# A change to a kernel

A Trainium2 kernel in Tile. Each change is traced through the code before it is run; then its result is given, and at the end why.

## The inputs

From the reference program:

~~~python
D_MODEL = 1024
BATCH = 1
SEQ = 512
DEPTH = 1
CHUNK = 64
EPS = 1e-6
POOL_WINDOWS = (2, 4, 8, 16)
POOL_WIDTH = D_MODEL
POOL_GROUP = POOL_WIDTH // len(POOL_WINDOWS)
LRU_WIDTH = D_MODEL
LRU_BLOCKS = 16
LRU_BLOCK = LRU_WIDTH // LRU_BLOCKS
CONV_WIDTH = 4
LRU_C = 8.0
SB_HEADS = 8
SB_HEAD_DIM = 128
SB_WIDTH = SB_HEADS * SB_HEAD_DIM
Q_BLOCK = 128
N_BRANCH = 3
IN_COLS = POOL_WIDTH + LRU_WIDTH + 3 * SB_WIDTH + N_BRANCH * D_MODEL
D_FF = ((8 * D_MODEL + 3 * 256 - 1) // (3 * 256)) * 256
kernel_name = "hybrid_pool_rglru_stickbreak_block"
_drawn_inputs = setup_inputs
def setup_inputs(seed: int = 0) -> dict:
    key = jax.random.key(seed)
    ks = jax.random.split(key, 24)
    f32 = jnp.float32
    nrm = lambda k, shape, s: jax.random.normal(k, shape, f32) * s
    u = jax.random.uniform(ks[13], (DEPTH, LRU_WIDTH), f32, minval=0.9, maxval=0.999)
    p = u ** (1.0 / LRU_C)
    lru_lambda = jnp.log(p) - jnp.log1p(-p)
    return {
        "x": nrm(ks[0], (BATCH, SEQ, D_MODEL), 1.0),
        "norm_mix": 1.0 + nrm(ks[1], (DEPTH, D_MODEL), 0.02),
        "w_in": nrm(ks[2], (DEPTH, D_MODEL, IN_COLS), D_MODEL ** -0.5),
        "b_gate": nrm(ks[3], (DEPTH, N_BRANCH * D_MODEL), 0.01),
        "w_pool": nrm(ks[4], (DEPTH, len(POOL_WINDOWS), POOL_GROUP, POOL_GROUP), POOL_GROUP ** -0.5),
        "pool_scale": 1.0 + nrm(ks[5], (DEPTH, POOL_WIDTH), 0.1),
        "conv_w": nrm(ks[6], (DEPTH, CONV_WIDTH, LRU_WIDTH), CONV_WIDTH ** -0.5),
        "conv_b": nrm(ks[7], (DEPTH, LRU_WIDTH), 0.01),
        "w_rg": nrm(ks[8], (DEPTH, LRU_BLOCKS, LRU_BLOCK, LRU_BLOCK), LRU_BLOCK ** -0.5),
        "b_rg": nrm(ks[9], (DEPTH, LRU_WIDTH), 0.01),
        "w_ig": nrm(ks[10], (DEPTH, LRU_BLOCKS, LRU_BLOCK, LRU_BLOCK), LRU_BLOCK ** -0.5),
        "b_ig": nrm(ks[11], (DEPTH, LRU_WIDTH), 0.01),
        "lru_lambda": lru_lambda,
        "q_norm": 1.0 + nrm(ks[14], (DEPTH, SB_HEAD_DIM), 0.02),
        "k_norm": 1.0 + nrm(ks[15], (DEPTH, SB_HEAD_DIM), 0.02),
        "w_branch": nrm(ks[16], (DEPTH, N_BRANCH, D_MODEL, D_MODEL), D_MODEL ** -0.5),
        "w_out": nrm(ks[17], (DEPTH, D_MODEL, D_MODEL), D_MODEL ** -0.5),
        "norm_ffn": 1.0 + nrm(ks[18], (DEPTH, D_MODEL), 0.02),
        "w_ffn_gate": nrm(ks[19], (DEPTH, D_MODEL, D_FF), D_MODEL ** -0.5),
        "w_ffn_up": nrm(ks[20], (DEPTH, D_MODEL, D_FF), D_MODEL ** -0.5),
        "w_ffn_down": nrm(ks[21], (DEPTH, D_FF, D_MODEL), D_FF ** -0.5),
    }
def setup_inputs(seed=0):
    import zlib
    import numpy as np
    out = dict(_drawn_inputs(seed))
    spreads = {}
    factors = {'norm_mix': 3.849,
     'b_gate': 8.0,
     'b_rg': 56.405,
     'b_ig': 48.043,
     'q_norm': 8.0,
     'k_norm': 8.0,
     'norm_ffn': 4.571,
     'conv_b': 6.204}
    for name, (base, spread) in spreads.items():
        noise = np.random.default_rng([zlib.crc32(name.encode()), seed]).standard_normal(out[name].shape)
        drawn = base * np.exp(spread * noise) if base else spread * noise
        out[name] = __import__('jax').numpy.asarray(drawn.astype(out[name].dtype))
    for name, factor in factors.items():
        out[name] = (out[name] * factor).astype(out[name].dtype)
    return out
~~~

## The kernel

This version passes the check below. Lines that stand in the diff are not repeated here, as marked.

~~~python
from contextlib import ExitStack
import concourse.bass as bass
import concourse.tile as tile
from concourse import mybir
from concourse.masks import make_identity
from concourse._compat import with_exitstack
F32 = mybir.dt.float32
F32R = mybir.dt.float32r
BF16 = mybir.dt.bfloat16
AF = mybir.ActivationFunctionType
ALU = mybir.AluOpType
AX = mybir.AxisListType
PSUM = bass.MemoryType.PSUM
P = 128
S = 512
D = 1024
KT = D // P
NS = S // P
DFF = 2816
NF = DFF // P
EPS = 1e-6
HD = 128
QSCALE = float(HD) ** -0.5
NEG = -1.0e30
VEC_SIZES = [
    ("norm_mix", 8), ("b_gate", 24), ("pool_scale", 8), ("conv_w", 32), ("conv_b", 8),
    ("b_rg", 8), ("b_ig", 8), ("lru_lambda", 8), ("q_norm", 1), ("k_norm", 1), ("norm_ffn", 8),
]
VOFF = {}
_o = 0
for _n, _s in VEC_SIZES:
# ... lines 32 to 39 stand in the diff
def layer_kernel(ctx: ExitStack, tc: tile.TileContext, x, xt, vecs, w_in, w_pool, w_rg, w_ig,
                 w_branch, w_out, w_fg, w_fu, w_fd, out):
    nc = tc.nc
    act = nc.scalar.activation
    dve = nc.vector
    cst = ctx.enter_context(tc.tile_pool(name="cst", bufs=1))
    wp = ctx.enter_context(tc.tile_pool(name="wp", bufs=3))
    mp = ctx.enter_context(tc.tile_pool(name="mp", bufs=8))
    specs = []
    def cols(ap, k0, nk, c0, nc_):
        return ap[k0 * P:(k0 + nk) * P, c0:c0 + nc_].rearrange("(k p) c -> p k c", p=P)
    def add_chunk256(key, ap, c0):
        specs.append((key + (0,), cols(ap, 0, 4, c0, 256), 4, 256))
# ... lines 53 to 59 stand in the diff
        add_chunk256(("br", br, c), w_branch[br], c * 256)
    def add_pool(g):
        add_chunk256(("pool", g), w_in, g * 256)
    def add_lru(c):
        add_chunk256(("lru", c), w_in, 1024 + c * 256)
    add_pool(0)
    add_pool(1)
    add_gate(0, 0)
    add_pool(2)
    add_gate(0, 1)
    add_pool(3)
    add_gate(0, 2)
    add_lru(0)
    add_branch(0, 0)
    add_gate(0, 3)
    for c in range(1, 4):
# ... lines 76 to 92 stand in the diff
    for c in range(4):
        add_chunk256(("out", c), w_out, c * 256)
    for c in range(NF // 2):
        add_chunk256(("fg", c), w_fg, c * 256)
        add_chunk256(("fu", c), w_fu, c * 256)
    for e in range(2):
        for k in range(NF // 2):
            specs.append((("fd", e, k), cols(w_fd, 2 * k, 2, e * 512, 512), 2, 512))
    ready = {}
    state = {"i": 0}
    def load_split(src, shape, name, hl_alloc, dma_only=False):
        raw = wp.tile(shape, F32, tag="raw", name="raw" + name)
        nc.sync.dma_start(raw, src)
        hi, lo = hl_alloc(name)
        def split():
            act(hi, raw, AF.Copy)
            dve.tensor_tensor(lo, raw, hi.bitcast(F32), ALU.subtract)
        if dma_only:
            return hi, lo, split
        split()
        return hi, lo
    def emit_next():
        i = state["i"]
        if i >= len(specs):
            return
        key, src, a, b = specs[i]
        state["i"] = i + 1
        if i == 0:
            hi = wp.tile([P, a, b], F32R, tag="whi", name="whi0")
            lo = wp.tile([P, a, b], F32R, tag="wlo", name="wlo0")
            raw = wp.tile([P, a, b], F32, tag="raw", name="raw0")
            state["first"] = lambda c: (
                nc.sync.dma_start(raw[:, c, :], src[:, c, :]),
                act(hi[:, c, :], raw[:, c, :], AF.Copy),
                dve.tensor_tensor(lo[:, c, :], raw[:, c, :], hi[:, c, :].bitcast(F32), ALU.subtract))
            ready[key] = hi, lo
            return
        ready[key] = load_split(src, [P, a, b], str(i), lambda n: (
            wp.tile([P, a, b], F32R, tag="whi", name="whi" + n),
            wp.tile([P, a, b], F32R, tag="wlo", name="wlo" + n)))
    def weights(*key):
        while key not in ready:
            emit_next()
        while len(ready) < 3 and state["i"] < len(specs):
            emit_next()
        return ready.pop(key)
    def mm3(ps, lh, ll, rh, rl, start, stop):
        nc.tensor.matmul(ps, lh, rh, start=start, stop=False)
        nc.tensor.matmul(ps, lh, rl, start=False, stop=False)
        nc.tensor.matmul(ps, ll, rh, start=False, stop=stop)
    vt = cst.tile([P, NV], F32, tag="vt", name="vt")
    nc.sync.dma_start(vt, vecs)
    def vcol(name, i=0):
        o = VOFF[name] + i
        return vt[:, o:o + 1]
    idn = cst.tile([P, P], F32, tag="idn", name="idn")
    make_identity(nc, idn)
    ones = cst.tile([P, P], F32, tag="ones", name="ones")
    nc.gpsimd.memset(ones, 1.0)
    def use_log_exp():
        if state.get("act") != "log_exp":
            tc.keep_in_program_order(nc.scalar.preload_act_table_set("natural_log_exp_and_others"))
            state["act"] = "log_exp"
    def rsqrt(y, ms, n, sfx):
        t = cst.tile([P, n], F32, tag="rsq" + sfx, name="rsq" + sfx)
        use_log_exp()
        act(t, ms, AF.Ln)
        act(t, t, AF.Exp, scale=-0.5)
        dve.tensor_tensor(y, t, t, ALU.mult)
        dve.tensor_tensor(y, y, ms, ALU.mult)
# ... lines 163 to 170 stand in the diff
        return slot(name, F32R)
    def split_hl(src, nm):
        h = slot_r(nm + "h")
        l = slot_r(nm + "l")
        act(h, src, AF.Copy)
        dve.tensor_tensor(l, src, h.bitcast(F32), ALU.subtract)
        return h, l
    bg = []
    def tick(n=1):
        for _ in range(n):
            if bg:
                bg.pop(0)()
    def chan_chunk(key, rhs, nticks=0, pool=pmm):
        pss = [pool.tile([P, S], F32, tag="mm", name="ps_" + "_".join(map(str, key)) + f"_{j}")
               for j in range(2)]
        for half in range(2):
            wh, wl = weights(*key, half)
            for j in range(2):
                for kk in range(4):
                    k = 4 * half + kk
                    cs = slice(j * P, (j + 1) * P)
                    mm3(pss[j], wh[:, kk, cs], wl[:, kk, cs], rhs[k][0], rhs[k][1],
                        k == 0, k == KT - 1)
                tick(nticks)
        return pss
    def merge(br, c, pss, gts):
        for j in range(2):
            if br == 0:
                m = mp.tile([P, S], F32, tag="m", name=f"m{c}{j}")
                dve.tensor_tensor(m, pss[j], gts[j], ALU.mult)
                merged.append(m)
            else:
                m = merged[2 * c + j]
                dve.tensor_tensor(gts[j], pss[j], gts[j], ALU.mult)
# ... lines 205 to 217 stand in the diff
        ht = []
        def make_h(k):
            hh = slot_r(f"hh{k}")
            hl = slot_r(f"hl{k}")
            gcol = vcol("norm_mix", k)
            act(hh, xts[k], AF.Copy, scale=gcol)
            dve.scalar_tensor_tensor(hl, xts[k], gcol, hh.bitcast(F32), ALU.mult, ALU.subtract)
            ht.append((hh, hl))
        emit_next()
        for k in range(4):
            if k % 2 == 0:
                state["first"](slice(k, k + 2))
            load_xt(k)
            make_h(k)
        emit_next()
        for k in range(4, KT):
            load_xt(k)
            make_h(k)
        emit_next()
        idb = cst.tile([P, P], BF16, tag="idb", name="idb")
        make_identity(nc, idb)
        mask = cst.tile([P, P], BF16, tag="mask", name="mask")
        nc.gpsimd.memset(mask, 0.0)
        nc.gpsimd.affine_select(out=mask, in_=mask, compare_op=ALU.is_gt, fill=NEG, base=0,
                                pattern=[[-1, P]], channel_multiplier=1)
        invpos = cst.tile([P, 16], F32, tag="invpos", name="invpos")
        for i in range(16):
            nc.gpsimd.memset(invpos[:, i:i + 1], 1.0 / (i + 1))
        wth = [ap1.tile([P, w], F32R, tag=f"wth{i}", name=f"wth{i}") for i, w in enumerate(WTW)]
        wtl = [ap1.tile([P, w], F32R, tag=f"wtl{i}", name=f"wtl{i}") for i, w in enumerate(WTW)]
        nc.gpsimd.memset(wth[2][:, 0:P].bitcast(F32), 0.0)
        nc.gpsimd.memset(wtl[2][:, 0:P].bitcast(F32), 0.0)
        rx16 = cst.tile([P, 16], F32, tag="rx16", name="rx16")
        rx2 = cst.tile([P, 16], F32, tag="rx2", name="rx2")
        rx = cst.tile([P, NS], F32, tag="rx", name="rx")
        rb = ap1.tile([P, S], F32, tag="rb", name="rb")
        def input_rms():
            ssq = cst.tile([P, NS, 2], F32, tag="ssqa", name="ssqa")
            ms = cst.tile([P, NS], F32, tag="msa", name="msa")
            for n, t in enumerate(staging("xs")):
                sj, ej = divmod(n, 2)
                nc.sync.dma_start(t, x[sj * P:(sj + 1) * P, ej * 512:(ej + 1) * 512])
                act(t, t, AF.Square, accum_out=ssq[:, sj, ej:ej + 1])
            dve.tensor_tensor(ms, ssq[:, :, 0], ssq[:, :, 1], ALU.add)
            dve.tensor_scalar(ms, ms, 1.0 / D, EPS, ALU.mult, ALU.add)
            rsqrt(rx, ms, NS, "a")
            bg[0:0] = [lambda: None, rms_broadcast]
        def rms_broadcast():
            ps = paux.tile([P, S], F32, tag="aux", name="rbps")
            for s in range(NS):
                dg = slot(f"dg{s}")
# ... lines 269 to 277 stand in the diff
        dve.tensor_scalar(qg, vcol("q_norm"), QSCALE, None, ALU.mult)
        lam = vt[:, VOFF["lru_lambda"]:VOFF["lru_lambda"] + 8]
        lt = [cst.tile([P, 8], F32, tag=f"lt{i}", name=f"lt{i}") for i in range(5)]
        nlam, eb, ex, s2, acc = lt
        dve.tensor_scalar(nlam, lam, -1.0, None, ALU.mult)
        dve.tensor_tensor(ex, nlam, lam, ALU.min)
        nc.gpsimd.memset(eb, 2.718281828459045)
        nc.gpsimd.tensor_tensor(ex, eb, ex, ALU.pow)
        dve.tensor_scalar(s2, ex, 2.0, None, ALU.add)
        dve.reciprocal(s2, s2)
        dve.tensor_tensor(ex, ex, s2, ALU.mult)
        dve.tensor_tensor(s2, ex, ex, ALU.mult)
        dve.tensor_scalar(acc, s2, 1.0 / 17, 1.0 / 15, ALU.mult, ALU.add)
        for n in (13, 11, 9, 7, 5, 3, 1):
            dve.tensor_tensor(acc, acc, s2, ALU.mult)
            dve.tensor_scalar(acc, acc, 1.0 / n, None, ALU.add)
        dve.tensor_tensor(acc, acc, ex, ALU.mult)
        dve.tensor_scalar(nlam, nlam, 0.0, 0.5, ALU.max, ALU.mult)
        dve.tensor_tensor(acc, acc, nlam, ALU.add)
        cpos = cst.tile([P, 8], F32, tag="cpos", name="cpos")
# ... lines 298 to 317 stand in the diff
        pool_w = {}
# ... lines 319 to 326 stand in the diff
        def evac_u(ps, name):
            u = slot(name)
            act(u, ps, AF.Copy)
            return u
        def pool_mean(g, j, u):
            w = 2 << g
            dve.tensor_tensor(u, u, rb, ALU.mult)
            prev, sh = u, 1
            while sh < w:
                nxt = slot(f"pw{g}{j}{sh}")
                dve.tensor_copy(nxt[:, 0:sh], prev[:, 0:sh])
                dve.tensor_tensor(nxt[:, sh:], prev[:, sh:], prev[:, 0:S - sh], ALU.add)
                prev = nxt
                sh *= 2
            dve.scalar_tensor_tensor(prev[:, 0:w - 1], prev[:, 0:w - 1], float(w),
                                     invpos[:, 0:w - 1], ALU.mult, ALU.mult)
            dve.scalar_tensor_tensor(u, prev, 1.0 / w, u, ALU.mult, ALU.subtract)
            ph = slot_r(f"ph{g}{j}")
            pl = slot_r(f"pl{g}{j}")
            act(ph, u, AF.Copy)
            dve.tensor_tensor(pl, u, ph.bitcast(F32), ALU.subtract)
            pool_p.setdefault(g, []).append((ph, pl))
        def pool_back(g, j):
            wh, wl = pool_w[g // 2]
            hl = pool_p[g]
            ps = paux.tile([P, S], F32, tag="aux", name=f"pps{g}{j}")
            for kk in range(2):
                k = 2 * (g % 2) + kk
                cs = slice(j * P, (j + 1) * P)
                mm3(ps, wh[:, k, cs], wl[:, k, cs], hl[kk][0], hl[kk][1], kk == 0, kk == 1)
            yh = slot_r(f"yph{g}{j}")
            yl = slot_r(f"ypl{g}{j}")
            sc = vcol("pool_scale", 2 * g + j)
            act(yh, ps, AF.Copy, scale=sc)
            dve.scalar_tensor_tensor(yl, ps, sc, yh.bitcast(F32), ALU.mult, ALU.subtract)
            ypool.append((yh, yl))
        def queue_pool_back(g):
            for j in range(2):
                bg.append(lambda j=j: pool_back(g, j))
            if g == 1:
                bg.append(lambda: load_pool_weights(1))
        def pool_chunk(g):
            pss = chan_chunk(("pool", g), ht, 1)
            us = [evac_u(pss[j], f"up{g}{j}") for j in range(2)]
            for j in range(2):
                bg.append(lambda j=j, u=us[j]: pool_mean(g, j, u))
            if g > 0:
                queue_pool_back(g - 1)
        def gate_evac(br, c, pss):
            gts = []
            for j in range(2):
                gt = slot(f"gt{br}{c}{j}")
                dve.tensor_tensor(gt, pss[j], rb, ALU.mult)
                state["act"] = "sigmoid"
                act(gt, gt, AF.Sigmoid, bias=vcol("b_gate", 8 * br + 2 * c + j))
                gts.append(gt)
            return gts
        lw = []
        def load_lru_weights():
            for nm, src in (("r", w_rg), ("i", w_ig)):
                raw = wp.tile([P, 8, P], F32, tag="raw", name="rawl" + nm)
                nc.gpsimd.memset(raw, 0.0)
                bd = src.rearrange("(t two) i j -> two i t j", two=2)
# ... lines 390 to 397 stand in the diff
        lru = {}
        def lru_conv(ct, u):
            dve.tensor_tensor(u, u, rb, ALU.mult)
            xc = slot(f"xc{ct}")
            dve.tensor_scalar(xc, u, vcol("conv_w", 24 + ct), vcol("conv_b", ct), ALU.mult, ALU.add)
            for d in range(1, 4):
                dve.scalar_tensor_tensor(xc[:, d:], u[:, 0:S - d], vcol("conv_w", 8 * (3 - d) + ct),
                                         xc[:, d:], ALU.mult, ALU.add)
            xh = slot_r(f"xch{ct}")
            xl = slot_r(f"xcl{ct}")
            act(xh, xc, AF.Copy)
            dve.tensor_tensor(xl, xc, xh.bitcast(F32), ALU.subtract)
            lru[ct] = [xc, xh, xl]
        def lru_gates(ct):
            xc, xh, xl = lru[ct]
            res = []
            for (hi, lo), bn, nm in ((lw[0], "b_rg", "r"), (lw[1], "b_ig", "i")):
                ps = paux.tile([P, S], F32, tag="aux", name=f"lg{nm}{ct}")
                mm3(ps, hi[:, ct, :], lo[:, ct, :], xh, xl, True, True)
                t = slot(f"lt{nm}{ct}")
                act(t, ps, AF.Sigmoid, bias=vcol(bn, ct))
                res.append(t)
            r, ig = res
            dve.tensor_tensor(ig, ig, xc, ALU.mult)
            lru[ct] = [r, ig]
        def lru_tanh(cts):
            state["act"] = "lru"
            for ct in cts:
                t = slot(f"th{ct}")
                act(t, lru[ct][0], AF.Tanh, scale=cpos[:, ct:ct + 1])
                lru[ct].append(t)
        def lru_exp(cts):
            for ct in cts:
                r = lru[ct][0]
                act(r, r, AF.Exp, scale=cneg[:, ct:ct + 1])
        def lru_sqrt(cts):
            for ct in cts:
                s_ = slot(f"sq{ct}")
                act(s_, lru[ct][2], AF.Sqrt)
                lru[ct].append(s_)
        ylru = {}
        def lru_scan(ct):
            e, ix, t, s_ = lru.pop(ct)
            dve.scalar_tensor_tensor(t, e, 1.0, t, ALU.add, ALU.mult)
            dve.tensor_scalar(t, t, -1.0, 1.0, ALU.mult, ALU.add)
            dve.scalar_tensor_tensor(s_, t, 1.0, s_, ALU.add, ALU.mult)
            dve.tensor_tensor(s_, s_, ix, ALU.mult)
            h = slot(f"h{ct}")
            dve.tensor_tensor_scan(h, t, s_, 0.0, ALU.mult, ALU.add)
            ylru[ct] = h
        lru_late = []
        def lru_chunk(c):
            pss = chan_chunk(("lru", c), ht, 1)
            cts = (2 * c, 2 * c + 1)
            for j in range(2):
                u = evac_u(pss[j], f"lu{c}{j}")
                bg.append(lambda ct=cts[j], u=u: lru_conv(ct, u))
            bg.extend(lru_late)
            lru_late[:] = [lambda ct=ct: lru_scan(ct) for ct in cts]
            bg.extend([lambda ct=ct: lru_gates(ct) for ct in cts])
            bg.extend([lambda f=f: f(cts) for f in (lru_tanh, lru_exp, lru_sqrt)])
        g0 = {}
        def gate0(c):
            g0[c] = gate_evac(0, c, chan_chunk(("gate", 0, c), ht, 1))
        def branch0(c):
            merge(0, c, chan_chunk(("br", 0, c), ypool, 1), g0.pop(c))
        pool_chunk(0)
        load_pool_weights(0)
        input_rms()
        pool_chunk(1)
        gate0(0)
        pool_chunk(2)
        gate0(1)
        pool_chunk(3)
        queue_pool_back(3)
        bg.append(load_lru_weights)
        gate0(2)
        lru_chunk(0)
        branch0(0)
        gate0(3)
        for c in range(1, 4):
            lru_chunk(c)
            branch0(c)
        bg.extend(lru_late)
# ... lines 482 to 547 stand in the diff
                act(A, A, AF.Exp, scale=-1.0)
                act(A, A, AF.Ln, bias=1.0)
                dve.scalar_tensor_tensor(A, zz, 0.0, A, ALU.max, ALU.add)
                for t, c0, n in ZSEG.values():
                    if t == a:
                        seg = A[:, c0:c0 + n][:, ::-1]
                        dve.tensor_tensor_scan(seg, ones[:, 0:1].to_broadcast([P, n]), seg, 0.0,
                                               ALU.mult, ALU.add)
# ... lines 556 to 562 stand in the diff
                for n, (c0, blocks) in enumerate(((0, [(i, 0) for i in range(4)]),
                                                  (0, [(i, 1) for i in range(1, 4)]),
                                                  (P, [(3, 3), (2, 2), (3, 2)]))):
                    pt = paux.tile([P, S], F32, tag="aux", name=f"pw{h}_{n}")
                    for m, (i, k) in enumerate(blocks):
                        a, zc, _ = ZSEG[i]
                        zc += k * P
                        nc.tensor.transpose(pt[:, m * P:(m + 1) * P], st["A", a][:, zc:zc + P], idn)
                    w = len(blocks) * P
                    act(wth[n][:, c0:c0 + w], pt[:, 0:w], AF.Copy)
                    dve.tensor_tensor(wtl[n][:, c0:c0 + w], pt[:, 0:w],
                                      wth[n][:, c0:c0 + w].bitcast(F32), ALU.subtract)
            def yout():
# ... lines 576 to 615 stand in the diff
        merge(2, c, chan_chunk(("br", 2, c), ysb_hl), g2[c])
# ... lines 617 to 625 stand in the diff
        act(onesr, ones, AF.Copy)
        sqsum = hp.tile([P, S], F32, tag="sqsum", name="sqsum", bufs=1)
        x1 = []
        h2 = []
        for c in range(4):
            xr = []
            for j in range(2):
                t = scratch(f"xr{c}{j}")
                nc.sync.dma_start(t, xt[(2 * c + j) * P:(2 * c + j + 1) * P, :])
                xr.append(t)
            pss = chan_chunk(("out", c), mt)
            for j in range(2):
                k = 2 * c + j
                t = mp.tile([P, S], F32, tag="m", name=f"x1{k}")
# ... lines 640 to 646 stand in the diff
                h2.append((hh, hl))
                if k == 0:
                    act(sqsum, t, AF.Square)
                else:
                    sq = scratch(f"sq2{k}")
                    act(sq, t, AF.Square)
                    dve.tensor_tensor(sqsum, sqsum, sq, ALU.add)
        rb2 = hp.tile([P, S], F32, tag="rb2", name="rb2", bufs=1)
        def rms2():
            sh = slot_r("sqh")
            sl = slot_r("sql")
            act(sh, sqsum, AF.Copy)
            dve.tensor_tensor(sl, sqsum, sh.bitcast(F32), ALU.subtract)
            ps = pp.tile([P, S], F32, tag="mm", name="ps_rms2")
            nc.tensor.matmul(ps, onesr, sh, start=True, stop=False)
            nc.tensor.matmul(ps, onesr, sl, start=False, stop=True)
            ms = scratch("ms2")
            t = scratch("rst2")
            dve.tensor_scalar(ms, ps, 1.0 / D, EPS, ALU.mult, ALU.add)
            tc.keep_in_program_order(nc.scalar.preload_act_table_set("natural_log_exp_and_others"))
            act(t, ms, AF.Ln)
            act(t, t, AF.Exp, scale=-0.5)
            dve.tensor_tensor(rb2, t, t, ALU.mult)
            dve.tensor_tensor(rb2, rb2, ms, ALU.mult)
            dve.tensor_scalar(rb2, rb2, -0.5, 1.5, ALU.mult, ALU.add)
            dve.tensor_tensor(rb2, rb2, t, ALU.mult)
        acts = []
        bg.extend([lambda: None, rms2])
        for c in range(NF // 2):
            pg = chan_chunk(("fg", c), h2, 1)
            pu = chan_chunk(("fu", c), h2, 0, pp)
            for j in range(2):
                sg = scratch(f"sg{c}{j}")
                dve.tensor_tensor(sg, pg[j], rb2, ALU.mult)
                act(sg, sg, AF.Silu)
# ... lines 682 to 688 stand in the diff
                for j in range(4):
                    cs = slice(j * P, (j + 1) * P)
                    for kk in range(2):
                        k = 2 * kc + kk
                        mm3(pss[j], wh[:, kk, cs], wl[:, kk, cs], acts[k][0], acts[k][1],
                            k == 0, k == NF - 1)
            for j in range(4):
                c = 4 * e + j
                o = scratch(f"o{c}")
                dve.tensor_tensor(o, pss[j], rb2, ALU.mult)
                dve.tensor_tensor(o, o, x1[c], ALU.add)
                nc.sync.dma_start(out[c * P:(c + 1) * P, :], o)
_INS = ["x", "xt", "vecs", "w_in", "w_pool", "w_rg", "w_ig", "w_branch", "w_out",
        "w_ffn_gate", "w_ffn_up", "w_ffn_down"]
def kernel(**inputs):
    import numpy as _np
    import concourse.bacc as _bacc
    import concourse.tile as _tile
    from concourse import mybir as _mybir
    from concourse.bass_utils import run_bass_kernel_spmd as _run
    nc = _bacc.Bacc("TRN2", target_bir_lowering=False, num_devices=1)
    lay = {n: inputs[n][0] for n in _INS if n not in ("xt", "vecs")}
    lay["xt"] = inputs["x"][0].T
    lay["vecs"] = _np.concatenate([inputs[n].reshape(-1, P) for n, _ in VEC_SIZES]).T
    arrays, args = {}, []
    for name in _INS:
        a = _np.ascontiguousarray(lay[name])
        arrays[f"in_{name}_dram"] = a
        args.append(nc.dram_tensor(f"in_{name}_dram", a.shape, _mybir.dt.from_np(a.dtype),
                                   kind="ExternalInput").ap())
    o = nc.dram_tensor("out_0_dram", (D, S), F32, kind="ExternalOutput").ap()
    with _tile.TileContext(nc) as tc:
        layer_kernel(tc, *args, o)
    r = _run(nc, [arrays], core_ids=[0])
    return _np.ascontiguousarray(r.results[0]["out_0_dram"].T)[None]
~~~

## The check

Each version is built for the chip and then run in the instruction-level simulator with its race detector on. The run must end, and the outputs must be finite and agree with the reference within bounds. A version can fail by a data race, a semaphore race, a deadlock, NaN or inf, wrong values, a read of memory that it has not written, or a refusal by the build. The simulator fills memory that was never written with NaN and refuses most reads of bytes that still belong to an earlier tile. Tile gives a tile its slot at its first write; tiles of one tag take their slots in the order in which the code first writes them, while other ready work may be reordered; a deadlock over slots is found when the kernel is built. The race detector takes semaphore waits and drains, with what follows from them, as order. Queue order serves between TensorE's matmuls and transposes, except in the row-tile case below; on another engine it does not order a compute instruction's write after an earlier compute instruction's read, whatever the distance. It also counts as data races, when nothing orders them, two engines on one PSUM bank and 32-partition quadrant, reads included; two matmuls from different row tiles of one tiling mode into one bank and quadrant; and two Pool instructions in which different Q7 cores both read or both write the same 16 partitions, the cores being counted from each operand's start partition. A wait on an engine's compute instruction covers its earlier compute instructions. Most reads of SBUF or PSUM bytes last written under another tensor's name are refused, padding included.

## Change 1, to the kernel above

~~~diff
--- before.py
+++ after.py
@@ -32,8 +32,9 @@
     VOFF[_n] = _o
     _o += _s
 NV = _o
-ZSEG = {3: (0, 0, 512), 0: (1, 0, 128), 2: (1, 128, 384), 1: (1, 512, 256)}
-ZW = (512, 768)
+ZSEG = {3: (0, 0, 512), 0: (1, 0, 128), 2: (1, 128, 384), 1: (2, 0, 256)}
+ZORDER = ((3,), (0, 2), (1,))
+ZW = (512, 512, 256)
 WTSEG = {0: (0, 0, 0), 1: (1, 0, 1), 3: (2, 0, 2), 2: (2, 256, 2)}
 WTW = (512, 384, 512)
 @with_exitstack
@@ -53,7 +54,9 @@
         specs.append((key + (1,), cols(ap, 4, 4, c0, 256), 4, 256))
     def add_qkv(g):
         for t in range(3):
-            add_chunk256(("qkv", g, t), w_in, 2048 + t * 1024 + g * 256)
+            for kp in range(4):
+                specs.append((("qkv", g, t, kp),
+                              cols(w_in, 2 * kp, 2, 2048 + t * 1024 + g * 512, 512), 2, 512))
     def add_gate(br, c):
         add_chunk256(("gate", br, c), w_in, 5120 + br * 1024 + c * 256)
     def add_branch(br, c):
@@ -76,17 +79,13 @@
         add_lru(c)
         add_branch(0, c)
     add_qkv(0)
-    for c in range(2):
+    for c in range(3):
         add_gate(1, c)
         add_branch(1, c)
     add_qkv(1)
-    for c in range(2, 4):
-        add_gate(1, c)
-        add_branch(1, c)
-    add_qkv(2)
-    add_gate(2, 0)
-    add_qkv(3)
-    for c in range(1, 4):
+    add_gate(1, 3)
+    add_branch(1, 3)
+    for c in range(4):
         add_gate(2, c)
     for c in range(4):
         add_branch(2, c)
@@ -163,8 +162,8 @@
         dve.tensor_scalar(y, y, -0.5, 1.5, ALU.mult, ALU.add)
         dve.tensor_tensor(y, y, t, ALU.mult)
     merged = []
-    sp = ctx.enter_context(tc.tile_pool(name="sp", bufs=52))
-    pmm = ctx.enter_context(tc.tile_pool(name="pmm", bufs=3, space=PSUM))
+    sp = ctx.enter_context(tc.tile_pool(name="sp", bufs=56))
+    pmm = ctx.enter_context(tc.tile_pool(name="pmm", bufs=4, space=PSUM))
     def slot(name, dt=F32):
         return sp.tile([P, S], dt, tag="s", name=name)
     def slot_r(name):
@@ -205,13 +204,11 @@
                 dve.tensor_tensor(m, m, gts[j], ALU.add)
     with ExitStack() as mix:
         ap1 = mix.enter_context(tc.tile_pool(name="ap1", bufs=1))
-        pz = mix.enter_context(tc.tile_pool(name="pz", bufs=1, space=PSUM))
+        pz = mix.enter_context(tc.tile_pool(name="pz", bufs=2, space=PSUM))
         paux = mix.enter_context(tc.tile_pool(name="paux", bufs=2, space=PSUM))
         def staging(nm):
-            a = ap1.tile([P, 4, S], F32, tag="qk", name=nm, bufs=1)
-            return [a[:, k, :] for k in range(4)] + [
-                ap1.tile([P, S], F32, tag=t, name=f"{nm}{t}{i}", bufs=2)
-                for t in ("A0", "A1") for i in range(2)]
+            ab = [ap1.tile([P, 4, S], F32, tag=t, name=nm + t) for t in ("q", "k")]
+            return [ab[k // 4][:, k % 4, :] for k in range(KT)]
         xts = staging("xt")
         def load_xt(k):
             nc.sync.dma_start(xts[k], xt[k * P:(k + 1) * P, :])
@@ -269,9 +266,8 @@
                 dve.tensor_scalar(dg[:, 0:P], idn, rx[:, s:s + 1], None, ALU.mult)
                 nc.tensor.matmul(ps[:, s * P:(s + 1) * P], ones, dg[:, 0:P], start=True, stop=True)
             dve.tensor_copy(rb, ps)
-            for t in range(2):
-                for j in range(2):
-                    dve.tensor_copy(rx16.rearrange("p (t s j) -> p t s j", t=2, j=2)[:, t, :, j], rx)
+            for j in range(4):
+                dve.tensor_copy(rx16.rearrange("p (s j) -> p s j", j=4)[:, :, j], rx)
             dve.tensor_tensor(rx2, rx16, rx16, ALU.mult)
             dve.tensor_scalar(rx2, rx2, 1.0 / HD, None, ALU.mult)
         qg = cst.tile([P, 1], F32, tag="qg", name="qg")
@@ -298,20 +294,19 @@
         cneg = cst.tile([P, 8], F32, tag="cneg", name="cneg")
         dve.tensor_scalar(cpos, acc, 8.0, None, ALU.mult)
         dve.tensor_scalar(cneg, acc, -16.0, None, ALU.mult)
-        def tok_chunk(key, nticks=0):
-            pss = [pmm.tile([P, 2, 256], F32, tag="mm", name="ps_" + "_".join(map(str, key)) + f"_{j}")
-                   for j in range(2)]
-            for half in range(2):
-                wh, wl = weights(*key, half)
-                for h in range(2):
-                    for s in (2 * h, 2 * h + 1):
-                        ts_ = slice(s * P, (s + 1) * P)
-                        for kk in range(4):
-                            k = 4 * half + kk
-                            mm3(pss[h][:, s % 2, :], ht[k][0][:, ts_], ht[k][1][:, ts_],
-                                wh[:, kk, :], wl[:, kk, :], k == 0 and s % 2 == 0,
-                                k == KT - 1 and s % 2 == 1)
-                    tick(nticks)
+        def tok_chunk(key):
+            pss = [pmm.tile([P, S], F32, tag="mm", name="ps_" + "_".join(map(str, key)) + f"_{j}")
+                   for j in range(NS)]
+            for kp in range(4):
+                wh, wl = weights(*key, kp)
+                for s in range(NS):
+                    ts_ = slice(s * P, (s + 1) * P)
+                    for kk in range(2):
+                        k = 2 * kp + kk
+                        mm3(pss[s], ht[k][0][:, ts_], ht[k][1][:, ts_], wh[:, kk, :], wl[:, kk, :],
+                            k == 0, k == KT - 1)
+                    if s % 2 == 1:
+                        tick()
             return pss
         ypool = []
         pool_p = {}
@@ -319,8 +314,8 @@
         def load_pool_weights(h):
             raw = wp.tile([P, 4, 256], F32, tag="raw", name=f"rawp{h}")
             nc.sync.dma_start(raw, w_pool[2 * h:2 * h + 2].rearrange("g (k p) c -> p (g k) c", p=P))
-            hi = ap1.tile([P, 4, 256], F32R, tag="lhr", name=f"wph{h}", bufs=1)
-            lo = ap1.tile([P, 4, 256], F32R, tag="llr", name=f"wpl{h}", bufs=1)
+            hl = ap1.tile([P, 2, 4, 256], F32R, tag="q", name=f"wphl{h}")
+            hi, lo = hl[:, 0], hl[:, 1]
             act(hi, raw, AF.Copy)
             dve.tensor_tensor(lo, raw, hi.bitcast(F32), ALU.subtract)
             pool_w[h] = (hi, lo)
@@ -390,8 +385,8 @@
                 for two in range(2):
                     q = slice(64 * two, 64 * two + 64)
                     nc.sync.dma_start(raw[q, :, q], bd[two])
-                hi = ap1.tile([P, 8, P], F32R, tag="lh" + nm, name="lh" + nm)
-                lo = ap1.tile([P, 8, P], F32R, tag="ll" + nm, name="ll" + nm)
+                hl = ap1.tile([P, 2, 8, P], F32R, tag={"r": "q", "i": "k"}[nm], name="lw" + nm)
+                hi, lo = hl[:, 0], hl[:, 1]
                 act(hi, raw, AF.Copy)
                 dve.tensor_tensor(lo, raw, hi.bitcast(F32), ALU.subtract)
                 lw.append((hi, lo))
@@ -482,66 +477,64 @@
         ysb = {}
         ysb_hl = {}
         def qkv_group(g):
-            nticks = 1
-            qk = ap1.tile([P, 2, NS, 256], F32, tag="qk", name=f"qk{g}", bufs=1)
-            ssq = ap1.tile([P, 16], F32, tag="assq", name=f"assq{g}", bufs=2)
-            rs = ap1.tile([P, 16], F32, tag="ars", name=f"ars{g}", bufs=2)
-            for t in range(2):
-                pss = tok_chunk(("qkv", g, t), nticks)
-                for h in range(2):
-                    act(qk[:, t, 2 * h:2 * h + 2, :], pss[h], AF.Copy)
-                    sq = slot(f"sq{g}{t}{h}")
-                    act(sq, qk[:, t, 2 * h:2 * h + 2, :].rearrange("p a b -> p (a b)"), AF.Square)
-                    dve.tensor_reduce(ssq[:, 8 * t + 4 * h:8 * t + 4 * h + 4],
+            qk, rss = [], []
+            for t, tag in ((0, "q"), (1, "k")):
+                tile_ = ap1.tile([P, NS, 512], F32, tag=tag, name=f"{tag}{g}")
+                ssq = ap1.tile([P, 16], F32, tag="assq", name=f"assq{g}{t}", bufs=2)
+                rs = ap1.tile([P, 16], F32, tag="ars", name=f"ars{g}{t}", bufs=4)
+                pss = tok_chunk(("qkv", g, t))
+                for s in range(NS):
+                    act(tile_[:, s, :], pss[s], AF.Copy)
+                    sq = slot(f"sq{g}{t}{s}")
+                    act(sq, tile_[:, s, :], AF.Square)
+                    dve.tensor_reduce(ssq[:, 4 * s:4 * s + 4],
                                       sq.rearrange("p (a b) -> p a b", b=HD), AX.X, ALU.add)
-            dve.tensor_tensor(ssq, ssq, rx2, ALU.mult)
-            dve.tensor_scalar(ssq, ssq, EPS, None, ALU.add)
-            rsqrt(rs, ssq, 16, f"q{g}")
-            dve.tensor_tensor(rs, rs, rx16, ALU.mult)
+                dve.tensor_tensor(ssq, ssq, rx2, ALU.mult)
+                dve.tensor_scalar(ssq, ssq, EPS, None, ALU.add)
+                rsqrt(rs, ssq, 16, f"q{g}{t}")
+                dve.tensor_tensor(rs, rs, rx16, ALU.mult)
+                qk.append(tile_)
+                rss.append(rs)
             v = []
-            queue_attention(g, qk, v, rs)
-            pss = tok_chunk(("qkv", g, 2), nticks)
-            for h in range(2):
-                vh = slot_r(f"v{g}{h}h")
-                vl = slot_r(f"v{g}{h}l")
-                for i in range(2):
-                    act(vh[:, 256 * i:256 * i + 256], pss[h][:, i, :], AF.Copy,
-                        scale=rx[:, 2 * h + i:2 * h + i + 1])
-                for i in range(2):
-                    c = slice(256 * i, 256 * i + 256)
-                    dve.scalar_tensor_tensor(vl[:, c], pss[h][:, i, :], rx[:, 2 * h + i:2 * h + i + 1],
-                                             vh[:, c].bitcast(F32), ALU.mult, ALU.subtract)
+            queue_attention(g, qk, v, rss)
+            pss = tok_chunk(("qkv", g, 2))
+            for s in range(NS):
+                vh = slot_r(f"v{g}{s}h")
+                vl = slot_r(f"v{g}{s}l")
+                rc = rx[:, s:s + 1]
+                act(vh, pss[s], AF.Copy, scale=rc)
+                dve.scalar_tensor_tensor(vl, pss[s], rc, vh.bitcast(F32), ALU.mult, ALU.subtract)
                 v.append((vh, vl))
-        def head_tasks(g, j, qk, v, rs):
-            h = 2 * g + j
+        def head_tasks(g, j, qk, v, rss):
+            h = 4 * g + j
+            hd = slice(j * HD, (j + 1) * HD)
             st = {}
             def scale():
                 for t in range(2):
-                    blk = qk[:, t, :, j * HD:(j + 1) * HD]
-                    r = rs.rearrange("p (t s j) -> p t s j", t=2, j=2)[:, t, :, j:j + 1]
+                    blk = qk[t][:, :, hd]
+                    r = rss[t].rearrange("p (s j) -> p s j", j=4)[:, :, j:j + 1]
                     dve.tensor_tensor(blk, blk, r.to_broadcast([P, NS, HD]), ALU.mult)
             def trans():
                 for t, gcol in ((0, qg), (1, vcol("k_norm"))):
                     pt = paux.tile([P, S], F32, tag="aux", name=f"pq{h}{t}")
                     for s in range(NS):
-                        nc.tensor.transpose(pt[:, s * P:(s + 1) * P],
-                                            qk[:, t, s, j * HD:(j + 1) * HD], idn)
+                        nc.tensor.transpose(pt[:, s * P:(s + 1) * P], qk[t][:, s, hd], idn)
                     a = slot_r(f"qkh{h}{t}")
                     b = slot_r(f"qkl{h}{t}")
                     act(a, pt, AF.Copy, scale=gcol)
                     dve.scalar_tensor_tensor(b, pt, gcol, a.bitcast(F32), ALU.mult, ALU.subtract)
                     st[t] = (a, b)
             def scores(a):
-                z = pz.tile([P, 512 * (a + 1)], F32, tag=f"z{a}", name=f"z{h}_{a}")
+                z = pz.tile([P, S], F32, tag="z", name=f"z{h}_{a}")
                 qh, ql = st[0]
                 kh, kl = st[1]
-                for i in ((3,), (0, 2, 1))[a]:
+                for i in ZORDER[a]:
                     _, c0, n = ZSEG[i]
                     ii = slice(i * P, (i + 1) * P)
                     w = max(n, 256)
                     mm3(z[:, c0:c0 + w], qh[:, ii], ql[:, ii], kh[:, 0:w], kl[:, 0:w], True, False)
                     nc.tensor.matmul(z[:, c0 + n - P:c0 + n], idb, mask, start=False, stop=True)
-                A = ap1.tile([P, ZW[a]], F32, tag=f"A{a}", name=f"A{h}_{a}", bufs=2)
+                A = ap1.tile([P, S], F32, tag="A", name=f"A{h}_{a}", bufs=5)[:, 0:ZW[a]]
                 zz = z[:, 0:ZW[a]]
                 act(A, zz, AF.Abs)
                 use_log_exp()
@@ -556,7 +549,7 @@
                 dve.tensor_tensor(A, zz, A, ALU.subtract)
                 st["A", a] = A
             def expw():
-                for a in range(2):
+                for a in range(3):
                     A = st["A", a]
                     act(A, A, AF.Exp)
             def wtrans():
@@ -576,40 +569,41 @@
                 ps = paux.tile([P, S], F32, tag="aux", name=f"py{h}")
                 for n, k in enumerate((0, 1, 2, 3)):
                     t, c0, q0 = WTSEG[k]
-                    vh, vl = v[k // 2]
-                    vs = slice((k % 2) * 256 + j * HD, (k % 2) * 256 + (j + 1) * HD)
+                    vh, vl = v[k]
                     ws = slice(c0, c0 + (4 - q0) * P)
-                    mm3(ps[:, q0 * P:], vh[:, vs], vl[:, vs], wth[t][:, ws], wtl[t][:, ws],
+                    mm3(ps[:, q0 * P:], vh[:, hd], vl[:, hd], wth[t][:, ws], wtl[t][:, ws],
                         n == 0, n == 3)
-                if g < 2:
+                if g == 0:
                     y = slot(f"ysb{h}")
                     dve.tensor_copy(y, ps)
                     ysb[h] = y
                 else:
                     ysb_hl[h] = split_hl(ps, f"ys{h}")
-            return scale, trans, lambda: scores(0), lambda: scores(1), expw, wtrans, yout
+            return (scale, trans, lambda: scores(0), lambda: scores(1), lambda: scores(2), expw,
+                    wtrans, yout)
         def queue_attention(g, *qkv):
-            a, b = head_tasks(g, 0, *qkv), head_tasks(g, 1, *qkv)
-            nop = lambda: None
-            bg.extend([nop, a[0], b[0], a[1], a[2], a[3], b[1], a[4], b[2], a[5], b[3], a[6],
-                       nop, b[4], nop, b[5], nop, b[6]])
+            at = (0, 1, 2, 3, 4, 6, 7, 9)
+            period = 6
+            todo = {}
+            for j in range(4):
+                for p, f in zip(at, head_tasks(g, j, *qkv)):
+                    todo.setdefault(period * j + p, []).append(f)
+            bg.append(lambda: None)
+            for p in range(max(todo) + 1):
+                bg.append(lambda fs=todo.get(p, ()): [f() for f in fs])
         def gate_branch(br, cs):
             for c in cs:
                 gts = gate_evac(br, c, chan_chunk(("gate", br, c), ht, 1))
                 merge(br, c, chan_chunk(("br", br, c), ylru_hl, 1), gts)
         qkv_group(0)
         ylru_hl = [split_hl(ylru.pop(ct), f"yl{ct}") for ct in range(KT)]
-        gate_branch(1, (0, 1))
+        gate_branch(1, (0, 1, 2))
         qkv_group(1)
-        gate_branch(1, (2, 3))
-        qkv_group(2)
-        def gate2(c, n=1):
-            return gate_evac(2, c, chan_chunk(("gate", 2, c), ht, n))
-        g2 = [gate2(0)]
+        gate_branch(1, (3,))
+        g2 = [gate_evac(2, c, chan_chunk(("gate", 2, c), ht, 1)) for c in range(3)]
         for h in range(4):
             bg.append(lambda h=h: ysb_hl.update({h: split_hl(ysb.pop(h), f"ys{h}")}))
-        qkv_group(3)
-        g2 += [gate2(1), gate2(2, 2), gate2(3, 2)]
+        g2.append(gate_evac(2, 3, chan_chunk(("gate", 2, 3), ht, 2)))
         tick(len(bg))
     mt = []
     for c in range(4):
@@ -617,9 +611,9 @@
         for j in range(2):
             mt.append(split_hl(merged[2 * c + j], f"mt{c}{j}"))
     with ExitStack() as ffn:
-        hp = ffn.enter_context(tc.tile_pool(name="hp", bufs=16))
+        hp = ffn.enter_context(tc.tile_pool(name="hp", bufs=8))
         tp = ffn.enter_context(tc.tile_pool(name="tp", bufs=6))
-        pp = ffn.enter_context(tc.tile_pool(name="pp", bufs=5, space=PSUM))
+        pp = ffn.enter_context(tc.tile_pool(name="pp", bufs=4, space=PSUM))
         def scratch(name):
             return tp.tile([P, S], F32, tag="t", name=name)
         onesr = cst.tile([P, P], F32R, tag="onesr", name="onesr")
@@ -640,7 +634,7 @@
                 dve.tensor_tensor(t, pss[j], xr[j], ALU.add)
                 x1.append(t)
                 gcol = vcol("norm_ffn", k)
-                hh = hp.tile([P, S], F32R, tag="h", name=f"h2h{k}")
+                hh = slot_r(f"h2h{k}")
                 hl = hp.tile([P, S], F32R, tag="h", name=f"h2l{k}")
                 act(hh, t, AF.Copy, scale=gcol)
                 dve.scalar_tensor_tensor(hl, t, gcol, hh.bitcast(F32), ALU.mult, ALU.subtract)
@@ -682,7 +676,7 @@
                 dve.tensor_tensor(sg, sg, pu[j], ALU.mult)
                 acts.append(split_hl(sg, f"a{c}{j}"))
         for e in range(2):
-            pss = [(pmm if e == 1 and j < 3 else pp).tile([P, S], F32, tag="mm", name=f"pd{e}{j}")
+            pss = [(pmm if e == 1 else pp).tile([P, S], F32, tag="mm", name=f"pd{e}{j}")
                    for j in range(4)]
             for kc in range(NF // 2):
                 wh, wl = weights("fd", e, kc)
~~~

### Trace

1. Hunks in order.
 - ZSEG/ZORDER/ZW: score segment 1 moves to a third tile (widths 512, 512, 256).
 - `add_qkv`: 4 specs of [P, 2, 512] per (g, t); spec order becomes two groups.
 - Pools: `sp` 52 to 56, `pmm` 3 to 4 banks, `pz` to one tag with 2 bufs.
 - `staging`: eight blocks now come from two [P, 4, S] tiles, tags "q" and "k", in `ap1` (bufs=1).
 - `rx16` layout; `tok_chunk` uses four PSUM tiles and 8 ticks.
 - `load_pool_weights`: tile [P, 2, 4, 256], tag "q". `load_lru_weights`: tags "q" and "k".
 - `qkv_group`, `head_tasks`, `queue_attention`: four heads per group, A tag "A" with 5 bufs.
 - FFN: `hp` 16 to 8, `h2h` moves to `sp`, `pp` 5 to 4.

2. PSUM total. Mix phase: `pmm` 4 + `pz` 2 + `paux` 2 = 8 banks. FFN phase: `pmm` 4 + `pp` 4 = 8. Both fit the eight 2 KiB banks per partition.

3. SBUF in bytes per partition.
 - `cst`, visible tiles padded to 32: 480 + 512 + 512 + 256 + 256 + 3·64 + 32 (rx) + 32 + 32 + 32 (ssqa, msa, rsqa) + 32 (qg) + 160 + 64 + 256 (four rsq tags) + 512 = 3360.
 - `wp`: 3·3·4096 = 36864. `mp`: 16384. `sp`: 56·2048 = 114688.
 - `ap1`: q, k 16384; wth, wtl 11264; rb 2048; A 10240; assq 128; ars 256; sum 40320.
 - Total 211616. The earlier version's FFN phase is 3360 + 36864 + 16384 + 106496 + 49152 = 212256, which was accepted. The new mix total is lower and is under about 208 KiB. The new FFN phase is 3360 + 36864 + 16384 + 114688 + 32768 = 204064. Space closes.

4. Score banks. For a=1, segment 0 writes z[0:256] with start=True, then the mask accumulates on z[0:128]. Segment 2 then starts on z[128:512], clearing the bank's bits. Does that harm segment 0? The Trainium skill's PSUM page says that `first_mm` clears bits and not data, and segment 0 is already finished. Its mask at 384:512 accumulates on set bits. For a=2, z[0:256] is written and `zz` reads 256 columns. Nothing unwritten is read.

5. Weight keys. `weights("qkv", g, t, kp)` matches `("qkv", g, t, kp)`, and each piece has rows 2kp and 2kp+1 and 512 columns. The use order of qkv(0), gate/branch(1, 0..2), qkv(1), gate/branch(1, 3), gate 2 equals the spec order. `rx16` is now (s j) with j=4, matching `ssq[:, 4 * s:4 * s + 4]` and the `rss` view. Closed.

6. Tag "q" has one slot. Its writers in code order must be listed:
 - `staging("xt")`: the q tile holds blocks 0 to 3, read by `make_h(0..3)`; free after those.
 - `pool_chunk(0)` runs. Its bg entries `pool_mean(0, 0)` and `pool_mean(0, 1)` are queued and not yet issued.
 - `load_pool_weights(0)` runs: `act(hi, raw, AF.Copy)` first-writes `wphl0`, tag "q".
 - `input_rms()` runs: `staging("xs")` makes a second staging pair, and `nc.sync.dma_start(t, x[...])` for n=0 first-writes `xsq`, tag "q".

7. Can `xsq` take the slot? It needs the release of `wphl0`, which follows its last reader. Its last readers are `pool_back(g, j)` through `wh, wl = pool_w[g // 2]` for g = 0 and 1. Trace of bg: `input_rms` puts `[nop, rms_broadcast]` in front of the two means, giving 4 entries. `pool_chunk(1)` ticks 4 and empties it, then queues two means and `pool_back(0, 0)`, `pool_back(0, 1)`. These run in `gate0(0)`. `pool_chunk(2)` queues `pool_back(1, 0)` and `pool_back(1, 1)` after its two means. Every `pool_back` reader of `wphl0` is therefore later in the code than the first write of `xsq`.

8. Could scheduling let those readers go first, so that `wphl0` is released before `xsq` is written? `pool_back(0, j)` multiplies by `hl[kk]`, which is `ph, pl` from `pool_mean`. That begins with `dve.tensor_tensor(u, u, rb, ALU.mult)`. `rb` is written by `dve.tensor_copy(rb, ps)` in `rms_broadcast`, from `dg`, which scales `idn` by `rx[:, s:s + 1]`. `rx` comes from `rsqrt(rx, ms, NS, "a")`, and `ms` from `ssq`, which is the `accum_out` of the Square over the xs blocks, the first four of which lie in `xsq`.
 So `xsq` slot -> release of `wphl0` -> `pool_back` -> `pool_mean` -> `rb` -> `rx` -> `ssq` -> `xsq` write. This is a closed cycle through true data dependences, so reordering does not break it.

9. Could `xsq` take the slot before `wphl0`? Tiles of one tag are first written in code order, and the calls stand as `pool_chunk(0)`, `load_pool_weights(0)`, `input_rms()`, in a stretch that no hunk alters. Before the change the pool weights had tags "lhr" and "llr" while staging used "qk", "A0" and "A1", so no slot was shared. The change puts both on "q" with `bufs=1`. The finding stands.

10. Remaining "q"/"k" uses. `load_pool_weights(1)` is queued behind `pool_back(1, ...)`, so its order is sound. `load_lru_weights` is queued behind `pool_back(3, ...)`, also sound. Before `qkv_group(0)` bg holds 9 entries: 7 left after `branch0(3)` plus two scans. The last `lru_gates` are issued in the 8 ticks of the q chunk, before the q tile's first write. The weights' tag sharing is sound there.

11. Attention queue. It has 1 + 28 = 29 entries. The v chunk ticks 8: nop and p = 0 to 6. `yout` of head 0 is at p = 9, after `v` is filled. 21 entries remain, and three gate/branch pairs give 24 ticks, so group 0 ends before group 1. A tiles: head j's `wtrans` is at 6j+7 and head j+1's first scores at 6j+8, so three are live of 5. In `sp`, ht 16, ylru_hl 16, v 8, ysb up to 4, qk 4 and gates 2 to 4 stay under 56.

12. Group 1: 21 entries, minus 8 and 12 gives 1, plus four splits gives 5, and the last gate chunk ticks 8. All `ysb_hl` entries exist before branch 2. No second fault is found.

13. Ranking. The only fault is the cycle of steps 7 and 8. It is independent of schedule, and the builder's slot allocation meets it before any simulation. No operand rule or space limit is seen to refuse the kernel before it. The forecast is a deadlock over the single "q" slot between `wphl0` and the xs staging tile, found at build.

Verdict before the run: it deadlocks (chance of passing: 3 in 100).

### Result

The version deadlocked.

~~~text
DeadlockException: Deadlock detected!
Tile xsq_294 (needed by I-296, InstDMACopy from kernel.py::256) is waiting for a slot of tag 'q' of pool 'ap1' (bufs=1); all of that tag's slots are held by wphl0_289.
Tile ps_pool_2_0_544 (needed by I-552, InstMatmult from kernel.py::139) is waiting for a slot of tag 'mm' of pool 'pmm' (bufs=4); all of that tag's slots are held by ps_gate_0_0_0_428, ps_gate_0_0_1_429, ps_pool_1_0_322, ps_pool_1_1_323.
Tile whi9_578 (needed by I-580, InstActivation from kernel.py::107) is waiting for a slot of tag 'whi' of pool 'wp' (bufs=3); all of that tag's slots are held by whi6_432, whi7_488, whi8_548.
Tile raw12_734 (needed by I-735, InstDMACopy from kernel.py::104) is waiting for a slot of tag 'raw' of pool 'wp' (bufs=3); all of that tag's slots are held by raw10_612, raw11_674, raw9_576.
If the tiles on a line above must be live at the same time, raise bufs= for their tag or give some of them another tag.
  line 714, in kernel: with _tile.TileContext(nc) as tc:
~~~

## Trying a fix

Steps 6 to 8 found this fault: xsq_294, needed by I-296, waits for the single "q" slot of `ap1`, held by wphl0_289. The pmm, whi and raw lines are work stalled behind it. The repair must order the first write of xsq before that of wphl0.

~~~diff
--- before.py
+++ after.py
@@ -458,6 +458,6 @@
             merge(0, c, chan_chunk(("br", 0, c), ypool, 1), g0.pop(c))
         pool_chunk(0)
+        input_rms()
         load_pool_weights(0)
-        input_rms()
         pool_chunk(1)
         gate0(0)
~~~

xsq now follows the xt tile in "q" and is freed by its own Squares, which need no pool weights; wphl0 comes next, and its readers in `gate0(0)` and `gate0(1)` still follow it. No pool grows, so the 211616 bytes and 8 banks stand. `rawp0` is held until those Squares finish, which closes no cycle. The remaining risk is a fault in the attention queue or FFN that the early deadlock hid. Chance of passing: 87 in 100.

The patched version passed the check.

The pass confirms that the swapped calls remove the cycle and that no second fault was hidden for this check; the patched version was not run on a chip. The patch cures the fault and keeps the change whole, the shared "q" slot included. It gives up splitting the pool weights before the Squares over `xsq`. The order of the two first writes is not the only way out, as the try's "must" suggests: a tag of their own for the pool weights would also break the cycle, but it would add 8192 bytes to 211616 and exceed the limit of about 208 KiB unless space is freed elsewhere.

## Why change 1 failed

The deciding rule is stated with the check: tiles of one tag are first written in code order, so no reordering lets the staging tile go ahead of pool weights whose load is called first. With `bufs=1`, the later tile then waits for every reader of the earlier one. Before the change, "lhr" and "llr" kept the pool weights out of the staging slots, so either order of the two calls was sound.

On a chip. The build stops while the instructions are being ordered, so no program exists and nothing reaches a chip.

The trace in hindsight. The forecast was right, down to the pair of tiles and the build as the place of failure. Steps 6 to 8 decided it. Recounted: `ap1` 40320 bytes, mix total 211616, 9 entries before `qkv_group(0)`, 29 attention entries, 21 left after the v chunk; all agree. The failing build alone leaves the doubts of steps 4, 5 and 10 to 12 open. The patched version keeps those lines and moves only the load, so its pass settles them for this check. The trace named no second fault, and none showed.

To carry over. When a change gives tiles of different purposes one tag, list their first writes in code order. Wherever a later tile must wait for a slot that an earlier one holds, which with `bufs=1` is at every tile after the first, check that every use of the earlier tile can finish without data that comes through the later one.
